# A change to a kernel

A Trainium2 kernel in Tile. Each change is traced through the code before it is run; then its result is given, and at the end why.

## The inputs

From the reference program:

~~~python
D_MODEL = 1024
BATCH = 1
SEQ = 1024
DEPTH = 1
PLE_DIM = 256
RMS_EPS = 1e-6
RWKV_HEADS = 8
RWKV_HEAD_DIM = 64
RWKV_WIDTH = RWKV_HEADS * RWKV_HEAD_DIM
DECAY_LORA = 64
AAA_LORA = 64
GATE_LORA = 128
GN_EPS = 64e-5
RWKV_COLS = 3 * RWKV_WIDTH + DECAY_LORA + AAA_LORA + GATE_LORA
DIFF_HEADS = 4
DIFF_HEAD_DIM = 64
DIFF_QK_WIDTH = DIFF_HEADS * 2 * DIFF_HEAD_DIM
DIFF_V_DIM = 2 * DIFF_HEAD_DIM
DIFF_V_WIDTH = DIFF_HEADS * DIFF_V_DIM
DIFF_COLS = 2 * DIFF_QK_WIDTH + DIFF_V_WIDTH
ROPE_THETA = 10000.0
Q_BLOCK = 128
GATE_COLS = 2 * D_MODEL
IN_COLS = RWKV_COLS + DIFF_COLS + GATE_COLS
N_GROUPS = 4
EXPERTS_PER_GROUP = 8
N_EXPERTS = N_GROUPS * EXPERTS_PER_GROUP
TOP_K = 2
EXPERT_FF = 512
ROW_BLOCK = 128
kernel_name = 'hybrid_rwkv7_diffattn_hmoe_block'
~~~

The reference program's inputs, by name, type and shape:

~~~text
x: float32 [1, 1024, 1024]
p: float32 [1, 1, 1024, 256]
norm_mix: float32 [1, 1024]
w_in: float32 [1, 1024, 5376]
rwkv_mu: float32 [1, 1792]
rwkv_w0: float32 [1, 512]
rwkv_w2: float32 [1, 64, 512]
rwkv_a0: float32 [1, 512]
rwkv_a2: float32 [1, 64, 512]
rwkv_g2: float32 [1, 128, 512]
rwkv_k_k: float32 [1, 512]
rwkv_k_a: float32 [1, 512]
rwkv_r_k: float32 [1, 8, 64]
rwkv_ln_w: float32 [1, 512]
rwkv_ln_b: float32 [1, 512]
q_norm: float32 [1, 64]
k_norm: float32 [1, 64]
lambda_q1: float32 [1, 64]
lambda_k1: float32 [1, 64]
lambda_q2: float32 [1, 64]
lambda_k2: float32 [1, 64]
subln_w: float32 [1, 128]
w_branch_rwkv: float32 [1, 512, 1024]
w_branch_diff: float32 [1, 512, 1024]
w_out: float32 [1, 1024, 1024]
norm_ffn: float32 [1, 1024]
w_group: float32 [1, 1024, 4]
b_group: float32 [1, 4]
w_expert_router: float32 [1, 1024, 32]
b_expert_router: float32 [1, 32]
w_gate: float32 [1, 32, 1024, 512]
w_up: float32 [1, 32, 1024, 512]
w_down: float32 [1, 32, 512, 1024]
norm_ple: float32 [1, 1024]
w_ple_gate: float32 [1, 1024, 1024]
w_ple_proj: float32 [1, 256, 1024]
~~~

## The kernel

This version passes the check below. Parts that the changes do not touch are left out, as marked.

~~~python
import math
from contextlib import ExitStack
from itertools import chain
import concourse.bass as bass
import concourse.tile as tile
from concourse import mybir
import concourse._compat as _compat
def _warn_once_fixed(msg, *args, **kwargs):
    pass
_compat.warn_once_per_call_stack = _warn_once_fixed
_compat.log.warn_once_per_call_stack = _warn_once_fixed
try:
    bass.log.warn_once_per_call_stack = _warn_once_fixed
except Exception:
    pass
F32 = mybir.dt.float32
F32R = mybir.dt.float32r
I32 = mybir.dt.int32
AF = mybir.ActivationFunctionType
OP = mybir.AluOpType
AX = mybir.AxisListType
PSUM = bass.MemoryType.PSUM
DRAM = bass.MemoryType.DRAM
S = 1024
D = 1024
NT = S // 128
KT = D // 128
W = 512
RC = 1792
DC = 1536
NH = 8
EPS = 1e-6
GN_EPS = 64e-5
NEG = -3.0e38
C0 = math.exp(-0.5)
LAM_INIT = 0.8 - 0.6
NE = 32
FF = 512
def bcast_rows(ap, n, parts=128, off=0):
    return bass.AP(tensor=ap.tensor, offset=ap.offset + off, ap=[[0, parts], [1, n]])
class Kern:
    def __init__(self, ctx, tc, A, out, dbg=None):
        self.ctx, self.tc, self.nc, self.A, self.out = ctx, tc, tc.nc, A, out
        self.dbg = dbg or {}
        self.pcv = 3
        self.atn, self.w1gap, self.w1n, self.fln = 2.6, 4, 1.5, 0.6
    def pool(self, name, bufs=1, space=None, ctx=None, side="left"):
        kw = {"reuse_waits": "tile", "side": side} if space is None else {"space": space}
        return (ctx or self.ctx).enter_context(self.tc.tile_pool(name=name, bufs=bufs, **kw))
    def mm3(self, ps, lh, ll, rh, rl, start, stop):
        mm = self.nc.tensor.matmul
        mm(ps, lh, rh, start=start, stop=False)
        mm(ps, lh, rl, start=False, stop=False)
        mm(ps, ll, rh, start=False, stop=stop)
    def split(self, hi, lo, src, scale=None):
        nc = self.nc
        if scale is None:
            nc.scalar.activation(hi, src, AF.Copy)
            nc.vector.tensor_tensor(lo, src, hi.bitcast(F32), op=OP.subtract)
        else:
            nc.scalar.activation(hi, src, AF.Copy, scale=scale)
            nc.vector.scalar_tensor_tensor(lo, src, scale, hi.bitcast(F32), op0=OP.mult, op1=OP.subtract)
    def rsqrt(self, pool, x, n, tag):
        nc = self.nc
        y = pool.tile([128, n], F32, name=tag + "y", tag=tag + "y")
        t = pool.tile([128, n], F32, name=tag + "t", tag=tag + "t")
        yi, xi = y.bitcast(I32), x.bitcast(I32)
        nc.vector.tensor_scalar(yi, xi, 1, None, op0=OP.arith_shift_right)
        nc.vector.tensor_scalar(yi, yi, -1.0, float(0x5F3759DF), op0=OP.mult, op1=OP.add)
        for _ in range(3):
            nc.vector.tensor_mul(t, y, y)
            nc.vector.scalar_tensor_tensor(t, t, -0.5, x, op0=OP.mult, op1=OP.mult)
            nc.vector.scalar_tensor_tensor(y, t, 1.5, y, op0=OP.add, op1=OP.mult)
        return y
    def consts(self):
        nc, A = self.nc, self.A
        cp = self.pool("consts")
        self.cp = cp
        jp = cp.tile([128, 128], F32, name="jp")
        nc.gpsimd.iota(jp, pattern=[[1, 128]], base=0, channel_multiplier=-1,
                       allow_small_or_imprecise_dtypes=True)
        self.jp = jp
        ident = cp.tile([128, 128], F32, name="ident")
        nc.vector.tensor_scalar(ident, jp, 0.0, None, op0=OP.is_equal)
        self.ident = ident
        self.mask = cp.tile([128, 512], F32, name="gmask")
        for b in range(4):
            nc.vector.tensor_scalar(self.mask[:, b * 128:(b + 1) * 128], jp, 0.0, None,
                                    op0=OP.is_ge if b % 2 else OP.is_gt)
    def wkv_consts(self, cp):
        nc, A = self.nc, self.A
        jp = self.jp
        pidx = cp.tile([128, 1], F32, name="pidx")
        nc.gpsimd.iota(pidx, pattern=[[0, 1]], base=0, channel_multiplier=1,
                       allow_small_or_imprecise_dtypes=True)
        self.ht = cp.tile([128, 2], F32, name="ht")
        nc.vector.tensor_scalar(self.ht[:, 0:1], pidx, 64.0, -C0, op0=OP.is_ge, op1=OP.mult)
        nc.vector.tensor_scalar(self.ht[:, 1:2], pidx, 64.0, -C0, op0=OP.is_lt, op1=OP.mult)
        self.tmat = cp.tile([128, 128], F32, name="tmat")
        nc.vector.tensor_scalar(self.tmat, self.mask[:, 128:256], -C0, None, op0=OP.mult)
        nc.vector.tensor_scalar(self.tmat, self.tmat, self.ht[:, 1:2], None, op0=OP.subtract)
        self.mu = cp.tile([128, RC], F32, name="mu")
        nc.sync.dma_start(self.mu, bcast_rows(A["rwkv_mu"], RC))
        self.wa0 = cp.tile([128, 2 * W], F32, name="wa0")
# ... lines 105 to 107 left out
        self.wa2 = cp.tile([128, W], F32, name="wa2")
        nc.sync.dma_start(self.wa2[:64], A["rwkv_w2"][0])
        nc.sync.dma_start(self.wa2[64:], A["rwkv_a2"][0])
        self.g2 = cp.tile([128, W], F32, name="g2")
        nc.sync.dma_start(self.g2, A["rwkv_g2"][0])
    def wkv_rows(self, cp, names):
        for nm in names:
            t = cp.tile([128, W], F32, name=nm)
            self.nc.sync.dma_start(t, bcast_rows(self.A["rwkv_" + nm], W))
            setattr(self, nm, t)
    def stage_a(self, q, mid):
        nc, A = self.nc, self.A
        nm = q.tile([128, D], F32, name="nmix")
        xs = []
        ss = q.tile([128, NT], F32, name="xss")
        sq = q.tile([128, D], F32, name="xsq")
        for t in range(NT):
            x = q.tile([128, D], F32, name=f"xt{t}")
            nc.sync.dma_start(x, A["x"][0, t * 128:(t + 1) * 128, :])
            xs.append(x)
            if t == 3:
                nc.sync.dma_start(nm, bcast_rows(A["norm_mix"], D))
                mid()
        for g in range(2):
            gs = slice(4 * g, 4 * g + 4)
            for t in range(4 * g, 4 * g + 4):
                nc.scalar.activation(sq, xs[t], AF.Square, accum_out=ss[:, t:t + 1])
# ... lines 135 to 140 left out
    def transpose_split(self, src, hi, lo, n, off):
        nc = self.nc
        for b in range(0, n, 4):
            ps = self.ps.tile([128, 4, 128], F32, name="tp", tag="sb"[b // 4], bufs=3)
            for i in range(4):
                nc.tensor.transpose(ps[:, i, :], src[:, (b + i) * 128:(b + i + 1) * 128], self.ident)
            self.split(hi[:, b:b + 4, off:off + 128], lo[:, b:b + 4, off:off + 128], ps)
    def load_w(self, src, c0, n):
        nc = self.nc
        hi = self.wp.tile([128, KT, 256], F32R, name="whi", bufs=2)
        lo = self.wp.tile([128, KT, 256], F32R, name="wlo", bufs=2)
        for b in range(2):
            raw = self.wp.tile([128, KT // 2, 256], F32, name="wraw", bufs=1)
            ks = slice(4 * b, 4 * b + 4)
            nc.sync.dma_start(raw, src[b * 512:(b + 1) * 512, c0:c0 + n].rearrange("(k p) n -> p k n", p=128))
            self.split(hi[:, ks], lo[:, ks], raw)
        return hi, lo
    def inproj_tok(self, w, dst, row0, dcol):
        nc = self.nc
        hi, lo = w
        for t2 in range(NT // 2):
            ps = self.ps.tile([128, 2, 256], F32, name="pj", tag="a", bufs=2)
# ... lines 163 to 169 left out
            ev = self.wp.tile([128, 2, 256], F32, name="pjev", bufs=2)
# ... lines 171 to 174 left out
    def rwkv_setup(self):
        nc = self.nc
        q = self.wk
        self.ln_w = q.tile([128, W], F32, name="ln_w")
        nc.sync.dma_start(self.ln_w, bcast_rows(self.A["rwkv_ln_w"], W))
        self.Sb = []
        for i in range(2):
            s = q.tile([128, 4, 128], F32, name=f"S{i}", tag=f"S{i}", bufs=1)
            nc.gpsimd.memset(s, 0.0)
            self.Sb.append(s)
        self.Xd, self.XdT = [], []
        for i in range(2):
            if i == 0:
                a = q.tile([128, NH, 128], F32, name=f"Xd{i}", tag=f"Xd{i}", bufs=1)
                nc.gpsimd.memset(a, 0.0)
                self.Xd.append(a)
            b = q.tile([128, NH, 128], F32, name=f"XT{i}", tag=f"XT{i}", bufs=1)
            nc.gpsimd.memset(b, 0.0)
            self.XdT.append(b)
    def rwkv_prep(self, c):
        nc, q = self.nc, self.wq
        T = lambda n, shape, bufs=1: q.tile(shape, F32, name=n, tag=n, bufs=bufs)
        R = lambda n: q.tile([128, W], F32, name=n, tag="row", bufs=self.rowb)
        P = T(f"P{c % 2}", [128, RC], 1)
        nc.sync.dma_start(P, self.prd[c * 128 + 1:c * 128 + 129, :])
        Q = T("Q", [128, RC], 1)
# ... lines 201 to 211 left out
        pl = self.ps.tile([128, 512], F32, name="pl", tag="b", bufs=3)
# ... lines 213 to 218 left out
        for i in range(2):
            pu = self.ps.tile([128, W], F32, name="pu", tag="s", bufs=3)
# ... lines 221 to 226 left out
        pg = self.ps.tile([128, W], F32, name="pg", tag="s", bufs=3)
# ... lines 228 to 231 left out
        pc = self.ps.tile([128, W], F32, name="pc", tag="s", bufs=3)
# ... lines 233 to 240 left out
        pt = self.ps.tile([128, 4, 2], F32, name="pt", tag="s", bufs=3)
# ... lines 242 to 259 left out
        be = R("be")
        ka = R("ka")
        nc.gpsimd.tensor_tensor(be, kk, a, op=OP.mult)
# ... lines 263 to 277 left out
        AR = T("AR", [128, 4, 2, 128])
        BK = T("BK", [128, 4, 2, 128])
        n = 0
        for dst, srcs in ((AR, (al, rh)), (BK, (be, ka))):
            for half in range(2):
                ps = self.ps.tile([128, 2, 2, 128], F32, name="ptr", tag="b", bufs=3)
                for pp in range(2):
                    pr = 2 * half + pp
                    for i in range(2):
                        nc.tensor.transpose(ps[:, pp, i, :], srcs[i][:, pr * 128:(pr + 1) * 128], self.ident)
                if n % 2 == 0:
                    nc.scalar.activation(dst[:, 2 * half:2 * half + 2], ps, AF.Copy)
                else:
                    nc.vector.tensor_copy(dst[:, 2 * half:2 * half + 2], ps)
                n += 1
        yield
        LT = T("LT", [128, NH, 128])
        for hb in range(2):
            ps = self.ps.tile([128, 4, 128], F32, name="pLT", tag="b", bufs=3)
# ... lines 297 to 301 left out
        for b in range(4):
            sl = slice(32 * b, 32 * b + 32)
            nc.sync.dma_start(self.ld[c, :, b].rearrange("h s t -> s h t"), LT[sl, :, sl])
        nc.scalar.dma_start(self.sp["LT"][c], LT)
        for nm, t in (("AR", AR), ("BK", BK)):
            nc.scalar.dma_start(self.sp[nm][c], t)
        for nm, t in (("be", be), ("ka", ka), ("v", v), ("vb", vb), ("g", g)):
            nc.scalar.dma_start(self.sp["rows"][c, :, self.spi[nm]], t)
    def rwkv_gram(self, c, R):
        nc, q = self.nc, self.wk
        T = lambda n, shape, bufs=1: q.tile(shape, F32, name=n, tag=n, bufs=bufs)
        AR = T("AR", [128, 4, 2, 128], 2)
        BK = T("BK", [128, 4, 2, 128], 1)
        nc.sync.dma_start(BK, self.sp["BK"][c])
        nc.sync.dma_start(AR, self.sp["AR"][c])
        rw = T("rows", [128, 3, W], 2)
        nc.sync.dma_start(rw, self.sp["rows"][c, :, :3])
        rw2 = T("rows2", [128, 2, W])
        nc.sync.dma_start(rw2, self.sp["rows"][c, :, 3:])
        XT = T("LT", [128, NH, 128], 1)
        nc.sync.dma_start(XT, self.sp["LT"][c])
        G = T("G", [128, NH, 3, 128], self.gb)
        R.update({nm: rw[:, i] if i < 3 else rw2[:, i - 3] for nm, i in self.spi.items()})
        R.update(AR=AR, G=G, LT=XT)
        yield
        for h in range(NH):
# ... lines 328 to 330 left out
            ps = self.ps.tile([128, 3, 128], F32, name="pG", tag="s", bufs=3)
# ... lines 332 to 336 left out
    def rwkv_inv(self, c4, q, tag, bufs):
        nc = self.nc
        T = lambda n, shape, bufs=1: q.tile(shape, F32, name=n, tag=n, bufs=bufs)
        cs = slice(4 * c4, 4 * c4 + 4)
        big = lambda: T(tag, [128, 2, W], bufs).rearrange("p a n -> p (a n)").rearrange("p (i j) -> p i j", i=32)
        L = big()
        nc.sync.dma_start(L, self.ld[cs].rearrange("c h b s t -> (c h b) s t"))
        X = big()
# ... lines 345 to 358 left out
    def rwkv_levels(self, c, R):
        nc, q = self.nc, self.wk
        T = lambda n, shape, bufs=1: q.tile(shape, F32, name=n, tag=n, bufs=bufs)
        LT = R["LT"]
        Xd, XT = self.Xd[0], self.XdT[c % 2]
        for b in range(4):
            sl = slice(32 * b, 32 * b + 32)
            nc.sync.dma_start(Xd[sl, :, sl], self.xd[c, :, b].rearrange("h i j -> i h j"))
            nc.vector.transpose(XT[sl, :, sl], Xd[sl, :, sl])
        yield
        mm = nc.tensor.matmul
        Q = T("Q32", [128, NH, 32])
        ps = self.ps.tile([128, NH, 32], F32, name="pQ", tag="s", bufs=3)
# ... lines 372 to 378 left out
        ps = self.ps.tile([128, 2, NH, 32], F32, name="pQ2", tag="s", bufs=3)
# ... lines 380 to 389 left out
        Q = T("Q64", [128, NH, 64])
        ps = self.ps.tile([128, NH, 64], F32, name="pQ3", tag="s", bufs=3)
# ... lines 392 to 396 left out
        ps = self.ps.tile([128, NH, 64], F32, name="pQ4", tag="s", bufs=3)
# ... lines 398 to 402 left out
    def rwkv_step(self, c, R):
        nc, q = self.nc, self.wk
        T = lambda n, shape, bufs=1: q.tile(shape, F32, name=n, tag=n, bufs=bufs)
        G, AR, v, be, ka = R["G"], R["AR"], R["v"], R["be"], R["ka"]
        XT = self.XdT[c % 2]
        So, Sn = self.Sb[c % 2], self.Sb[(c + 1) % 2]
        mm = nc.tensor.matmul
        ps = self.ps.tile([128, W], F32, name="pR", tag="b", bufs=3)
# ... lines 411 to 419 left out
        ps = self.ps.tile([128, W], F32, name="pS", tag="b", bufs=3)
# ... lines 421 to 425 left out
        if c < NT - 1:
            ps = self.ps.tile([128, 4, 128], F32, name="pD", tag="b", bufs=3)
            for pr in range(4):
                cs = slice(pr * 128, (pr + 1) * 128)
                mm(ps[:, pr, :], be[:, cs], sa[:, cs], start=True, stop=False)
                mm(ps[:, pr, :], ka[:, cs], v[:, cs], start=False, stop=True)
# ... lines 432 to 440 left out
    def rwkv_out(self, c, R):
        nc, q = self.nc, self.wk
        T = lambda n, shape, bufs=1: q.tile(shape, F32, name=n, tag=n, bufs=bufs)
# ... lines 444 to 446 left out
        py = self.ps.tile([128, W], F32, name="pY", tag="b", bufs=3)
        for pr in range(4):
            if c:
                mm(py[:, pr * 128:(pr + 1) * 128], AR[:, pr, 1, :], So[:, pr, :], start=True, stop=False)
            for h in (2 * pr, 2 * pr + 1):
                o = slice(h * 64, h * 64 + 64)
                mm(py[:, o], G[:, h, 0, :], sa[:, o], start=not c, stop=False)
                mm(py[:, o], G[:, h, 2, :], v[:, o], start=False, stop=not c or bool(h % 2))
# ... lines 455 to 457 left out
        nc.vector.tensor_reduce(mn, h3(py), axis=AX.X, op=OP.add)
# ... lines 459 to 474 left out
        ps = self.ps.tile([128, 4, 128], F32, name="tpo", tag="b", bufs=3)
        for i in range(4):
            nc.tensor.transpose(ps[:, i, :], y[:, i * 128:(i + 1) * 128], self.ident)
        cs = slice(c % 4 * 128, c % 4 * 128 + 128)
        self.split(hi[:, :, cs], lo[:, :, cs], ps)
        if "o_r" in self.dbg:
            nc.sync.dma_start(self.dbg["o_r"][c * 128:(c + 1) * 128, :], y)
        yield
    def attn_consts(self, cp):
        nc, A = self.nc, self.A
        self.cneg = cp.tile([128, 512], F32, name="cneg")
        nc.gpsimd.memset(self.cneg, 0.0)
        nc.vector.tensor_scalar(self.cneg[:, 384:512], self.jp, 0.0, NEG, op0=OP.is_gt, op1=OP.mult)
        cs = cp.tile([128, NT, 128], F32, name="cs", tag="at1", bufs=1)
        nc.sync.dma_start(cs, A["rope"].rearrange("(t p) n -> p t n", p=128))
        gq = cp.tile([128, 2, 64], F32, name="gq")
# ... lines 491 to 493 left out
        self.cg = cp.tile([128, NT, 2, 64], F32, name="cg")
        self.sgn = cp.tile([128, NT, 2, 64], F32, name="sgn")
# ... lines 496 to 502 left out
        lv = cp.tile([128, 4, 64], F32, name="lv")
        for i, nm in enumerate(("lambda_q1", "lambda_k1", "lambda_q2", "lambda_k2")):
            nc.sync.dma_start(lv[:, i], bcast_rows(A[nm], 64))
        lp = cp.tile([128, 2, 64], F32, name="lp")
        nc.vector.tensor_mul(lp[:, 0], lv[:, 0], lv[:, 1])
        nc.vector.tensor_mul(lp[:, 1], lv[:, 2], lv[:, 3])
        le = cp.tile([128, 2], F32, name="le")
        nc.vector.tensor_reduce(le, lp, axis=AX.X, op=OP.add)
        nc.scalar.activation(le, le, AF.Exp)
        self.nlam = cp.tile([128, 1], F32, name="nlam")
        nc.vector.tensor_sub(self.nlam, le[:, 1:2], le[:, 0:1])
        nc.vector.tensor_scalar(self.nlam, self.nlam, -LAM_INIT, None, op0=OP.add)
        self.sub = cp.tile([128, 128], F32, name="subw")
        nc.sync.dma_start(self.sub, bcast_rows(A["subln_w"], 128))
        nc.vector.tensor_scalar(self.sub, self.sub, 1.0 - LAM_INIT, None, op0=OP.mult)
    def attn_pre(self, h, b, qk):
        nc, q = self.nc, self.at
        T = lambda n, shape, bufs=1: q.tile(shape, F32, name=n, tag=n, bufs=bufs)
        fl = lambda x: x.rearrange("p t i n -> p (t i n)")
        g64 = lambda x: x.rearrange("p t i (c n) -> p (t i c) n", c=2)
        nf = "p t i n -> p (t i) n"
        ts = slice(4 * b, 4 * b + 4)
        x = qk[:, ts]
        for i in range(2):
# ... lines 527 to 548 left out
    def attn_stack(self, qk, st):
        nc, q = self.nc, self.at
        T = lambda n, shape, bufs=1, dt=F32: q.tile(shape, dt, name=n, tag=n, bufs=bufs)
        Q = [T(f"Qs{c}", [128, S], 1, F32R) for c in range(2)]
        KH = [T(f"Kh{c}", [128, S], 1, F32R) for c in range(2)]
        KL = [T(f"Kl{c}", [128, S], 1, F32R) for c in range(2)]
        st.update(Q=Q, KH=KH, KL=KL)
        for b in range(2):
            bs = slice(b * 512, (b + 1) * 512)
            for c in range(2):
                for i in range(2):
                    ps = self.ps.tile([128, 4, 128], F32, name="tpa", tag="b", bufs=3)
# ... lines 561 to 566 left out
                    if i == 0:
                        nc.scalar.activation(Q[c][:, bs], pf, AF.Copy)
                        lo = Q[c][64:128, bs]
                        nc.vector.tensor_tensor(lo, pf[64:128], lo.bitcast(F32), op=OP.subtract)
                    else:
                        self.split(KH[c][:, bs], KL[c][:, bs], pf)
                yield
    def attention(self):
        nc, q = self.nc, self.at
        T = lambda n, shape, bufs=1, dt=F32: q.tile(shape, dt, name=n, tag=n, bufs=bufs)
        def load(h):
            qk = T("qk", [128, NT, 2, 128])
            return qk, chain(self.attn_pre(h, 0, qk), self.attn_pre(h, 1, qk))
        qk, pre = load(0)
        yield from pre
        for h in range(4):
            st = {}
# ... lines 584 to 586 left out
            if h < 3:
                qk, pre = load(h + 1)
            oh = T("oh", [128, NT, 128], 1)
            os = T("os", [128, NT], 2)
            late = None
            for t in range(NT):
# ... lines 593 to 598 left out
                if t % 2:
                    advance(pre)
            self.attn_values(NT - 1, late, v, oh, os)
            for _ in pre:
                pass
            nc.vector.tensor_scalar(os, os, 1.0 / 128, EPS, op0=OP.mult, op1=OP.add)
# ... lines 605 to 612 left out
    def attn_scores(self, t, Q, KH, KL):
        nc, q = self.nc, self.at
        T = lambda n, shape, bufs=1: q.tile(shape, F32, name=n, tag=n, bufs=bufs)
# ... lines 616 to 618 left out
        for c in range(2):
            pss = []
            mx = T("mx", [128, 4], 6)
            for b in range(nb):
                w = min(512, n - b * 512)
                ps = self.ps.tile([128, 512], F32, name="sc", tag="s", bufs=3)
                qs, ks = slice(t * 128, (t + 1) * 128), slice(b * 512, b * 512 + w)
                nc.tensor.matmul(ps[:, :w], Q[c][:, qs], KH[c][:, ks], start=True, stop=False)
                nc.tensor.matmul(ps[:, :w], Q[c][:, qs], KL[c][:, ks], start=False, stop=True)
                if b < nb - 1:
                    nc.vector.tensor_reduce(mx[:, 0:1], ps[:, :w], axis=AX.X, op=OP.max)
                else:
                    nc.vector.tensor_tensor_reduce(ps[:, :w], ps[:, :w], self.cneg[:, 512 - w:], 1.0,
                                                   mx[:, 0:1] if b else NEG, OP.add, OP.max, mx[:, 1:2])
                pss.append((ps, w))
            nc.vector.tensor_scalar(mx[:, 1:2], mx[:, 1:2], -1.0, None, op0=OP.mult)
            p = T(f"pr{c}", [128, S], 2)
# ... lines 636 to 638 left out
            if nb == 2:
                nc.vector.tensor_add(mx[:, 2:3], mx[:, 2:3], mx[:, 3:4])
            pr.append(p)
            sm.append(mx[:, 2:3])
        rc = T("rc", [128, 2], 3)
        nc.vector.reciprocal(rc[:, 0:1], sm[0])
        nc.vector.reciprocal(rc[:, 1:2], sm[1])
        nc.vector.scalar_tensor_tensor(rc[:, 1:2], rc[:, 1:2], self.nlam, sm[0], op0=OP.mult, op1=OP.mult)
        nc.vector.scalar_tensor_tensor(pr[0][:, :n], pr[1][:, :n], rc[:, 1:2], pr[0][:, :n],
                                       op0=OP.mult, op1=OP.add)
        return pr[0], rc
    def attn_values(self, t, late, v, oh, os):
        nc, q = self.nc, self.at
        T = lambda n, shape, bufs=1: q.tile(shape, F32, name=n, tag=n, bufs=bufs)
# ... lines 653 to 655 left out
        for b in range(nb):
            m = min(4, t + 1 - 4 * b)
            ps = self.ps.tile([128, 4, 128], F32, name="tpb", tag="b", bufs=3)
# ... lines 659 to 662 left out
        po = self.ps.tile([128, 128], F32, name="po", tag="b", bufs=3)
# ... lines 664 to 668 left out
    def gates(self, w, b):
        nc = self.nc
        hi, lo = w
        for j in range(2):
            for half in range(2):
                ps = self.ps.tile([128, 512], F32, name="pg8", tag="a", bufs=2)
# ... lines 675 to 678 left out
                ev = self.wp.tile([128, 512], F32, name="pjev", bufs=2)
# ... lines 680 to 683 left out
    def branch(self, i, half, oT, md):
        nc, q = self.nc, self.bp
        T = lambda n, shape, bufs=1, dt=F32: q.tile(shape, dt, name=n, tag=n, bufs=bufs)
        w = self.A[("w_branch_rwkv", "w_branch_diff")[i]]
        for j in range(KT):
# ... lines 689 to 696 left out
            ps = self.ps.tile([128, 512], F32, name="pbr", tag="a", bufs=2)
            for k in range(4):
                self.mm3(ps, wh[:, k, :], wl[:, k, :], oT[0][:, k, :], oT[1][:, k, :], start=(k == 0), stop=(k == 3))
            if i:
                nc.vector.scalar_tensor_tensor(md[:, j, :], gt, 1.0, ps, op0=OP.add, op1=OP.mult)
            else:
                m = T("btm", [128, 512], 2)
                nc.vector.scalar_tensor_tensor(m, gt, 1.0, ps, op0=OP.add, op1=OP.mult)
                nc.gpsimd.tensor_tensor(md[:, j, :], md[:, j, :], m, op=OP.add)
            yield
    def branch_diff(self, half, pool, md):
        nc = self.nc
        oT = [pool.tile([128, 4, 512], F32R, name=f"od{z}", tag=f"od{z}", bufs=1) for z in "hl"]
        for t in range(4):
            o = self.bp.tile([128, W], F32, name="orow", tag="orow", bufs=2)
            nc.sync.dma_start(o, self.od[half * 512 + t * 128:half * 512 + (t + 1) * 128, :])
            ps = self.ps.tile([128, 4, 128], F32, name="tpd", tag="a", bufs=2)
            for i in range(4):
                nc.tensor.transpose(ps[:, i, :], o[:, i * 128:(i + 1) * 128], self.ident)
            cs = slice(t * 128, t * 128 + 128)
            self.split(oT[0][:, :, cs], oT[1][:, :, cs], ps)
            yield
        yield from self.branch(1, half, oT, md)
    def load_big(self, pool, src, hi, lo, tag):
        nc = self.nc
        for k in range(KT):
            raw = pool.tile([128, D], F32, name=tag, tag=tag, bufs=2)
            nc.sync.dma_start(raw, src[k * 128:(k + 1) * 128, :])
            self.split(hi[:, k, :], lo[:, k, :], raw)
    def moe_consts(self, cp):
        nc, A = self.nc, self.A
        self.nffn = cp.tile([128, D], F32, name="nffn")
        nc.sync.dma_start(self.nffn, bcast_rows(A["norm_ffn"], D))
        self.wr = cp.tile([128, KT, 36], F32, name="wr")
        nc.sync.dma_start(self.wr[:, :, 0:4], A["w_group"][0].rearrange("(k p) n -> p k n", p=128))
        nc.sync.dma_start(self.wr[:, :, 4:36], A["w_expert_router"][0].rearrange("(k p) n -> p k n", p=128))
        nfc = cp.tile([128, KT], F32, name="nfc")
        nc.sync.dma_start(nfc, A["norm_ffn"][0].rearrange("(k p) -> p k", p=128))
        nc.vector.tensor_tensor(self.wr, self.wr, nfc[:, :, None].to_broadcast([128, KT, 36]), op=OP.mult)
        self.br = cp.tile([128, 36], F32, name="br")
        nc.sync.dma_start(self.br[:, 0:4], bcast_rows(A["b_group"], 4))
        nc.sync.dma_start(self.br[:, 4:36], bcast_rows(A["b_expert_router"], 32))
        self.desc4 = cp.tile([128, 4], F32, name="desc4")
        nc.vector.tensor_scalar(self.desc4, self.io128[:, :4], -1.0, 4.0, op0=OP.mult, op1=OP.add)
        self.desc8 = cp.tile([128, 8], F32, name="desc8")
        nc.vector.tensor_scalar(self.desc8, self.io128[:, :8], -1.0, 8.0, op0=OP.mult, op1=OP.add)
        self.ustr = cp.tile([128, 128], F32, name="ustr")
        nc.vector.tensor_scalar(self.ustr, self.jp, 0.0, None, op0=OP.is_gt)
    def out_proj(self, t, md, mm, w_hi, w_lo):
        nc, q = self.nc, self.rp
        T = lambda n, shape, bufs=1, dt=F32: q.tile(shape, dt, name=n, tag=n, bufs=bufs)
        rows = slice(t * 128, (t + 1) * 128)
        x = T("x2", [128, D], 3)
        nc.sync.dma_start(x, self.A["x"][0, rows, :])
        m_hi = mm.tile([128, KT, 128], F32R, name="mhi", tag="mhi", bufs=2)
        m_lo = mm.tile([128, KT, 128], F32R, name="mlo", tag="mlo", bufs=2)
# ... lines 753 to 755 left out
        for b in range(2):
            ps = self.ps.tile([128, 512], F32, name="pox", tag="a", bufs=2)
            cs = slice(b * 512, (b + 1) * 512)
            for k in range(KT):
                self.mm3(ps, m_hi[:, k, o:o + 128], m_lo[:, k, o:o + 128], w_hi[:, k, cs], w_lo[:, k, cs],
                         start=(k == 0), stop=(k == KT - 1))
            nc.vector.tensor_add(x[:, cs], x[:, cs], ps)
        nc.sync.dma_start(self.x2d[rows, :], x)
        if "x2" in self.dbg:
            nc.sync.dma_start(self.dbg["x2"][rows, :], x)
        h2 = mm.tile([128, D], F32, name="h2", tag="h2", bufs=2)
        ss = T("rss", [128, 1], 2)
# ... lines 768 to 770 left out
        nc.vector.scalar_tensor_tensor(h2, x, r, self.nffn, op0=OP.mult, op1=OP.mult)
        nc.sync.dma_start(self.h2d[rows, :], h2)
        hT = mm.tile([128, KT, 128], F32, name="h2T", tag="h2T", bufs=2)
        for b in range(2):
            ps = self.ps.tile([128, 4, 128], F32, name="tpr", tag="b", bufs=3)
# ... lines 776 to 779 left out
        pl = self.ps.tile([128, 36], F32, name="plg", tag="b", bufs=3)
# ... lines 781 to 786 left out
        V = nc.vector
# ... lines 788 to 823 left out
        pp = self.ps.tile([128, 32], F32, name="ppos", tag="b", bufs=3)
        nc.tensor.matmul(pp, self.ustr, ms, start=True, stop=(t == 0))
        if t:
            nc.tensor.matmul(pp, self.ones, self.mrun, start=False, stop=True)
        tmp = T("ptmp", [128, 2, 32], 2)
        V.tensor_tensor(tmp, oh[:, t], pp[:, None, :].to_broadcast([128, 2, 32]), op=OP.mult)
        V.tensor_reduce(self.pos[:, t], tmp, axis=AX.X, op=OP.add)
        for i in range(2):
            rid = T("rid", [128, 1], 2)
            V.tensor_scalar(rid, self.tokid, 2.0, float(t * 256 + i + 1), op0=OP.mult, op1=OP.add)
            P = T("ponehot", [128, 128], 2)
            R = T("rtab", [128, 32], 2)
# ... lines 836 to 838 left out
        if t == 0:
            V.tensor_copy(self.mrun, ms)
        else:
            V.tensor_add(self.mrun, self.mrun, ms)
    def ids_of(self, ps, ids, nb):
        V = self.nc.vector
        f = self.rt.tile([128, 32], F32, name="tabf", tag="tabf", bufs=2)[:, :nb]
        V.tensor_scalar(f, ps, 0.5, 8192.0, op0=OP.is_le, op1=OP.mult)
        V.scalar_tensor_tensor(f, ps, -1.0, f, op0=OP.add, op1=OP.add)
        V.tensor_copy(ids[:, 0], f)
        V.tensor_scalar(ids[:, 1], ids[:, 0], 1, None, op0=OP.arith_shift_right)
    def overflow(self, q):
        nc, V = self.nc, self.nc.vector
        T = lambda n, shape, bufs=1, dt=F32: q.tile(shape, dt, name=n, tag=n, bufs=bufs)
        ps = self.ps.tile([128, 16], F32, name="ptov", tag="b", bufs=3)
        pc = self.ps.tile([128, 32], F32, name="pcnt", tag="b", bufs=3)
        nc.tensor.matmul(pc, self.ones, self.mrun, start=True, stop=True)
        cnt = T("cnt", [128, 32])
        V.tensor_copy(cnt, pc)
        nov = T("nov", [128, 2, 32])
        V.tensor_scalar(nov[:, 0], cnt, 128.5, None, op0=OP.is_ge)
        for j in range(2, 8):
            V.tensor_scalar(nov[:, 1], cnt, 128.0 * j + 0.5, None, op0=OP.is_ge)
            V.tensor_add(nov[:, 0], nov[:, 0], nov[:, 1])
        st = T("ovst", [128, 2, 32])
        V.tensor_copy(st[:, 0], nov[:, 0])
        cur = 0
        for sh in (1, 2, 4, 8, 16):
            V.tensor_copy(st[:, 1 - cur, :sh], st[:, cur, :sh])
            V.tensor_add(st[:, 1 - cur, sh:], st[:, cur, sh:], st[:, cur, :32 - sh])
            cur = 1 - cur
        eb = T("eb", [128, 16, 32])
        V.tensor_tensor(eb, st[:, cur][:, None, :].to_broadcast([128, 16, 32]),
                        self.io128[:, :16][:, :, None].to_broadcast([128, 16, 32]), op=OP.is_le)
        ebs = T("ebs", [128, 17])
        V.tensor_reduce(ebs[:, :16], eb, axis=AX.X, op=OP.add)
        V.tensor_scalar(ebs[:, :16], ebs[:, :16], float(NE - 1), None, op0=OP.min)
        V.tensor_copy(ebs[:, 16:17], st[:, cur, 31:32])
        V.tensor_copy(self.ebi, ebs)
        V.tensor_sub(st[:, cur], st[:, cur], nov[:, 0])
        start = st[:, cur]
        pos = self.pos.rearrange("p t i -> p (t i)")
        n = 2 * NT
        w = T("ovw", [128, 4, n])
        V.tensor_scalar(w[:, 0], pos, 127.5, None, op0=OP.is_ge)
        for j in range(2, 8):
            V.scalar_tensor_tensor(w[:, 0], pos, 128.0 * j - 0.5, w[:, 0], op0=OP.is_ge, op1=OP.add)
        V.scalar_tensor_tensor(w[:, 1], w[:, 0], -128.0, pos, op0=OP.mult, op1=OP.add)
        big = T("ovb", [128, n, 32])
        V.tensor_tensor(big, self.oh.rearrange("p t i e -> p (t i) e"),
                        start[:, None, :].to_broadcast([128, n, 32]), op=OP.mult)
        V.tensor_reduce(w[:, 2], big, axis=AX.X, op=OP.add)
        V.tensor_scalar(w[:, 3], w[:, 0], 0.5, None, op0=OP.is_le)
        V.scalar_tensor_tensor(w[:, 3], w[:, 3], -100.0, w[:, 2], op0=OP.mult, op1=OP.add)
        V.scalar_tensor_tensor(w[:, 3], w[:, 0], -1.0, w[:, 3], op0=OP.add, op1=OP.add)
        rid = T("rids", [128, n])
        nc.gpsimd.iota(rid, pattern=[[256, NT], [1, 2]], base=1, channel_multiplier=2,
                       allow_small_or_imprecise_dtypes=True)
        for m in range(n):
            P = T("ponehot", [128, 128], 2)
            R = T("rtab", [128, 16], 2)
            V.tensor_scalar(P, self.io128, w[:, 1, m:m + 1], None, op0=OP.is_equal)
            V.tensor_scalar(R, self.io128[:, :16], w[:, 3, m:m + 1], rid[:, m:m + 1], op0=OP.is_equal, op1=OP.mult)
            nc.tensor.matmul(ps, P, R, start=(m == 0), stop=(m == n - 1))
        self.ids_of(ps, self.ido, 16)
    def weights(self, e):
        return [self.A[n][0, e] for n in ("w_gate", "w_up", "w_down")]
    def wdma(self, src, k, kn, cn, tag="ewr"):
        p, n = (self.ep, self.prb) if tag == "ewp" else (self.xp, self.rawb if tag == "ewr" else 1)
        raw = p.tile([128, kn * cn], F32, name=tag, tag=tag, bufs=n)
        self.nc.sync.dma_start(raw.rearrange("p (k n) -> p k n", n=cn), src[k * 128:(k + kn) * 128, :]
                               .rearrange("(k p) n -> p k n", p=128))
        return raw
    def wload(self, src, k, kn, cn, raw=None, pre="e"):
        q = self.xp
        if raw is None:
            raw = self.wdma(src, k, kn, cn, pre + "wr")
        n = self.hib if pre == "e" else 1
        hi = q.tile([128, kn * cn], F32R, name=pre + "wh", tag=pre + "wh", bufs=n)
        lo = q.tile([128, kn * cn], F32R, name=pre + "wl", tag=pre + "wl", bufs=n)
        self.split(hi, lo, raw)
        return [a.rearrange("p (k n) -> p k n", n=cn) for a in (hi, lo)]
    def chunks(self, weights, parts=1):
        wg, wu, wd = weights
        kn = 4 // parts
        up = [(w, k, kn, FF) for k in range(0, KT, kn) for w in (wg, wu)]
        return up + [(wd, k, kn // 2, D) for k in range(0, 4, kn // 2)]
    def expert_block(self, rid, tid, weights, nodep=None, raws=(), pre="e", parts=1):
        nc, q = self.nc, self.xp
        nb = 2
        T = lambda n, shape, bufs=1, dt=F32: q.tile(shape, dt, name="e" + n, tag="e" + n, bufs=bufs)
# ... lines 930 to 936 left out
        for b in range(2):
            ps = self.ps.tile([128, 4, 128], F32, name="tpx", tag="b", bufs=3)
# ... lines 939 to 941 left out
            self.split(xh[:, 4 * b:4 * b + 4, :], xl[:, 4 * b:4 * b + 4, :], ps)
        ch = self.chunks(weights, parts)
        raws = list(raws) + [None] * (len(ch) - len(raws))
        raws = iter(raws)
        ws = iter(ch)
        def nextw():
            got = next(raws)
            if isinstance(got, list):
                next(ws)
                return got
            return self.wload(*next(ws), got, pre)
        pg = self.ps.tile([128, 512], F32, name="peg", tag="a", bufs=2)
        pu = self.ps.tile([128, 512], F32, name="peu", tag="a", bufs=2)
# ... lines 955 to 964 left out
        ps = self.ps.tile([128, 4, 128], F32, name="tpy", tag="b", bufs=3)
# ... lines 966 to 971 left out
        py = [self.ps.tile([128, 512], F32, name="pey", tag="s", bufs=3) for _ in range(2)]
        kn = 2 // parts
        for n in range(2 * parts):
            hi, lo = nextw()
            for b in range(2):
                for i in range(kn):
                    k = n * kn + i
                    cs = slice(b * 512, (b + 1) * 512)
                    self.mm3(py[b], ah[:, k, :], alo[:, k, :], hi[:, i, cs], lo[:, i, cs],
                             start=(k == 0), stop=(k == 3))
# ... lines 982 to 985 left out
        if nodep is not None:
            for s in nodep:
                self.tc.declare_no_dep(st.ins, s.ins, reason="rows of other assignments")
            nodep.append(st)
    def overflow_loop(self):
        nc, tc, A = self.nc, self.tc, self.A
        n = nc.values_load(self.ebi[0:1, 16:17], min_val=0, max_val=15)
        with tc.For_i(0, n, 1) as i:
            e = nc.values_load(self.ebi[0:1, bass.ds(i, 1)], engines=[mybir.EngineType.SP],
                               min_val=0, max_val=NE - 1)
            nc.vector.tensor_copy(self.idc, self.ido[:, :, bass.ds(i, 1)].rearrange("p a b -> p (a b)"))
            ws = [A[nm][0, bass.ds(e, 1)].rearrange("o k n -> (o k) n") for nm in ("w_gate", "w_up", "w_down")]
            self.expert_block(self.idc[:, 0:1], self.idc[:, 1:2], ws, pre="o", parts=2)
    def ple_proj(self, pool):
        nc, A = self.nc, self.A
        T = lambda n, shape, bufs=2, dt=F32: self.bp.tile(shape, dt, name=n, tag=n, bufs=bufs)
        wh, wl = [pool.tile([128, 2, D], F32R, name=f"od{z}", tag=f"od{z}", bufs=1) for z in "hl"]
        for k in range(2):
            for b in range(2):
                raw = T("braw", [128, 512])
                cs = slice(b * 512, (b + 1) * 512)
                nc.sync.dma_start(raw, A["w_ple_proj"][0, k * 128:(k + 1) * 128, cs])
                self.split(wh[:, k, cs], wl[:, k, cs], raw)
        yield
        for t in range(NT):
            rows = slice(t * 128, (t + 1) * 128)
            p = T("orow", [128, 256])
            nc.sync.dma_start(p, A["p"][0, 0, rows, :])
            ps = self.ps.tile([128, 2, 128], F32, name="tpp", tag="a", bufs=2)
            for i in range(2):
                nc.tensor.transpose(ps[:, i, :], p[:, i * 128:(i + 1) * 128], self.ident)
            ph = T("bwh", [128, 2, 128], 2, F32R)
            pl = T("bwl", [128, 2, 128], 2, F32R)
            self.split(ph, pl, ps)
            for b in range(2):
                cs = slice(b * 512, (b + 1) * 512)
                o = T("btm", [128, 512])
                ps = self.ps.tile([128, 512], F32, name="ppp", tag="a", bufs=2)
                for k in range(2):
                    self.mm3(ps, ph[:, k, :], pl[:, k, :], wh[:, k, cs], wl[:, k, cs], start=(k == 0), stop=(k == 1))
                nc.scalar.activation(o, ps, AF.Copy)
                nc.scalar.dma_start(self.ppd[rows, cs], o)
                yield
    def final(self, t, w):
        nc, pool = self.nc, self.xp
        T = lambda n, shape, bufs=1, dt=F32: pool.tile(shape, dt, name=n, tag=n, bufs=bufs)
        rows = slice(t * 128, (t + 1) * 128)
        x = T("eye", [128, D], 2)
        nc.sync.dma_start(x, self.x2d[rows, :])
        y = T("ewr", [128, 2 * D], self.rawb).rearrange("p (k n) -> p k n", k=2)
        nc.sync.dma_start(y, self.yd[t * 256:(t + 1) * 256, :].rearrange("(p k) n -> p k n", k=2))
        pp = self.ep.tile([128, D], F32, name="fp", tag="ewp", bufs=self.prb)
        nc.sync.dma_start(pp, self.ppd[rows, :])
        for i in range(2):
            nc.vector.scalar_tensor_tensor(x, y[:, i], self.wt[:, t, i:i + 1], x, op0=OP.mult, op1=OP.add)
        if "x3" in self.dbg:
            nc.sync.dma_start(self.dbg["x3"][rows, :], x)
        h = self.xg[t % 2]
        ss = T("fss", [128, 1], 2)
        nc.scalar.activation(h, x, AF.Square, accum_out=ss)
        nc.vector.tensor_scalar(ss, ss, 1.0 / D, EPS, op0=OP.mult, op1=OP.add)
        r = self.rsqrt(pool, ss, 1, "fr")
        nc.vector.scalar_tensor_tensor(h, x, r, self.nple, op0=OP.mult, op1=OP.mult)
        hh = T("exh", [128, KT, 128], 2, F32R)
        hl = T("exl", [128, KT, 128], 2, F32R)
        for b in range(2):
            ps = self.ps.tile([128, 4, 128], F32, name="tpf", tag="b", bufs=3)
            for i in range(4):
                k = 4 * b + i
                nc.tensor.transpose(ps[:, i, :], h[:, k * 128:(k + 1) * 128], self.ident)
            self.split(hh[:, 4 * b:4 * b + 4, :], hl[:, 4 * b:4 * b + 4, :], ps)
        for b in range(2):
            cs = slice(b * 512, (b + 1) * 512)
            ps = self.ps.tile([128, 512], F32, name="pfg", tag="a", bufs=2)
            for k in range(KT):
                hi, lo = w[k // 2]
                self.mm3(ps, hh[:, k, :], hl[:, k, :], hi[:, k % 2, cs], lo[:, k % 2, cs],
                         start=(k == 0), stop=(k == KT - 1))
            s = T("eac", [128, FF], 2)
            nc.scalar.activation(s, ps, AF.Sigmoid)
            nc.vector.tensor_mul(s, s, pp[:, cs])
            nc.vector.tensor_add(x[:, cs], x[:, cs], s)
        nc.sync.dma_start(self.out[rows, :], x)
def advance(g):
    return next(g, StopIteration) is not StopIteration
def rope_const():
    import numpy as np
    inv = (np.float32(10000.0) ** (-np.arange(0, 64, 2, dtype=np.float32) / np.float32(64))).astype(np.float32)
    ang = np.arange(S, dtype=np.float32)[:, None] * inv[None, :]
    c, s = np.cos(ang), np.sin(ang)
    return np.ascontiguousarray(np.concatenate([c, c, -s, s], axis=1).astype(np.float32))
def CONSTS():
    return {"rope": rope_const()}
def build(tc, A, out, dbg=None):
    with ExitStack() as ctx:
        K = Kern(ctx, tc, A, out, dbg)
        nc = tc.nc
        K.ps = K.pool("psum", 1, PSUM)
        dr = K.pool("dram", 1, DRAM)
        dt = lambda n, shape, d=F32: dr.tile(shape, d, name=n)
        K.prd = dt("prd", [S + 1, RC])
        K.pdd = dt("pdd", [S, DC])
        K.ld = dt("ld", [NT, NH, 4, 32, 32])
        K.xd = dt("xd", [NT, NH, 4, 32, 32])
        K.sp = {"LT": dt("spLT", [NT, 128, NH, 128]), "AR": dt("spAR", [NT, 128, 4, 2, 128]), "BK": dt("spBK", [NT, 128, 4, 2, 128]),
                "rows": dt("sprows", [NT, 128, 5, W])}
        K.spi = {"v": 0, "be": 1, "ka": 2, "vb": 3, "g": 4}
        K.gd = dt("gd", [2 * D, S])
        K.od = dt("od", [S, W])
        K.x2d = dt("x2d", [S, D])
        K.h2d = dt("h2d", [S, D])
        K.yd = dt("yd", [2 * S, D])
        K.ppd = dt("ppd", [S, D])
        K.consts()
        rt = K.pool("rt")
        K.rt = rt
        K.oh = rt.tile([128, NT, 2, NE], F32, name="oh_all")
        K.wt = rt.tile([128, NT, 2], F32, name="wt")
        K.pos = rt.tile([128, NT, 2], F32, name="pos")
        K.mrun = rt.tile([128, NE], F32, name="mrun")
        K.ids = rt.tile([128, 2, 32], I32, name="ids")
        K.ido = rt.tile([128, 2, 16], I32, name="ido")
        K.idc = rt.tile([128, 2], I32, name="idc")
        K.ebi = rt.tile([128, 17], I32, name="ebi")
        K.hd = rt.tile([128, NT, 4, 2], F32, name="hd")
        K.io128 = rt.tile([128, 128], F32, name="io128")
        nc.gpsimd.iota(K.io128, pattern=[[1, 128]], base=0, channel_multiplier=0,
                       allow_small_or_imprecise_dtypes=True)
        K.ones = rt.tile([128, 128], F32, name="ones")
        nc.vector.memset(K.ones, 1.0)
        K.tokid = rt.tile([128, 1], F32, name="tokid")
        nc.gpsimd.iota(K.tokid, pattern=[[0, 1]], base=0, channel_multiplier=1,
                       allow_small_or_imprecise_dtypes=True)
        win = A["w_in"][0]
        L, R = ExitStack(), ExitStack()
        LP = ExitStack()
        hp = K.pool("hT", ctx=LP)
        K.hT_hi = [hp.tile([128, KT, 512], F32R, name=f"hh{i}") for i in range(2)]
        K.hT_lo = [hp.tile([128, KT, 512], F32R, name=f"hl{i}") for i in range(2)]
        K.wp = K.pool("wp", ctx=LP)
# ... lines 1126 to 1128 left out
        with ExitStack() as cx:
            sa = K.pool("sa", ctx=cx, side="right")
            K.stage_a(sa, lambda: ws.append(K.load_w(win, RC, 256)))
        wc = ExitStack()
        K.wkv_consts(K.pool("wc", ctx=wc, side="right"))
        K.at = K.pool("at", ctx=R, side="right")
        K.attn_consts(K.at)
        def dense():
            for n, (kind, b) in enumerate(order):
                if n + 1 < len(order):
                    k2, b2 = order[n + 1]
                    ws.append(K.load_w(win, col[k2] + b2 * 256, 256))
                if kind == "r":
                    g = K.inproj_tok(ws[n], K.prd, 1, b * 256)
                elif kind == "d":
                    g = K.inproj_tok(ws[n], K.pdd, 0, b * 256)
                else:
                    g = K.gates(ws[n], b)
                for _ in g:
                    yield
        def w1():
# ... lines 1150 to 1152 left out
            zt = K.wq.tile([128, RC], F32, name="Q", tag="Q", bufs=1)
# ... lines 1154 to 1156 left out
            while nxt < NT or live:
                if step % K.w1gap == 0 and nxt < NT:
                    live.append((nxt, K.rwkv_prep(nxt)))
                    nxt += 1
                for item in list(live):
                    if not advance(item[1]):
                        live.remove(item)
                        if item[0] in (3, 7):
                            live.append((-1, K.rwkv_inv(item[0] // 4, K.wq, "ua", 3)))
                step += 1
                yield
        def w2():
            Rs = [{} for _ in range(NT)]
            front = lambda c: chain(K.rwkv_gram(c, Rs[c]), K.rwkv_levels(c, Rs[c]))
            for c in range(-1, NT + 1):
                gs = [K.rwkv_step(c, Rs[c]) if 0 <= c < NT else iter(()),
                      K.rwkv_out(c - 1, Rs[c - 1]) if c > 0 else iter(()),
                      front(c + 1) if c + 1 < NT else iter(())]
                while any([advance(g) for g in gs]):
                    yield c
        def pump(g, n):
            K.credit += n
            while K.credit >= 1:
                K.credit -= 1
                if not advance(g):
                    return False
            return True
        gen, n, K.credit = K.attention(), 0, 0
        for _ in dense():
# ... lines 1186 to 1202 left out
        md = [mdp.tile([128, KT, 512], F32, name=f"md{i}") for i in range(2)]
        ob = [K.pool("ob1", ctx=B1, side="right")]
        K.bp = K.pool("bp", ctx=B1, side="right")
        ob.insert(0, K.pool("ob0", ctx=B2, side="right"))
        K.orT = [[ob[i].tile([128, 4, 512], F32R, name=f"or{i}{z}") for z in "hl"] for i in range(2)]
        K.gb = 2
        K.wk = K.pool("wk", ctx=LP)
# ... lines 1210 to 1212 left out
        K.credit = 0
        for c in w2():
            if not pump(fill, K.fln) and c >= 5:
                fill, late = late, iter(())
        for _ in chain(fill, late):
            pass
        LP.close()
        B2.close()
        K.ep = K.pool("ep")
        wop = K.pool("wop", ctx=L)
        w_hi = wop.tile([128, KT, D], F32R, name="woh")
        w_lo = wop.tile([128, KT, D], F32R, name="wol")
        K.load_big(wop, A["w_out"][0], w_hi, w_lo, "wor")
        K.prb = 5
        raws = [K.wdma(*ch, tag="ewp") for ch in K.chunks(K.weights(0))[:K.prb]]
        for _ in K.branch(0, 1, K.orT[1], md[1]):
            pass
        B1.close()
        K.rp = K.pool("rp", ctx=R, side="right")
        K.moe_consts(K.rp)
        K.ptab = K.ps.tile([128, NE], F32, name="ptab", tag="s", bufs=3)
        prev = iter(())
        for t in range(NT):
            g = K.out_proj(t, md[t // 4], K.rp, w_hi, w_lo)
            advance(g)
            advance(prev)
            prev = g
        advance(prev)
        K.ids_of(K.ptab, K.ids, 32)
        L.close()
        R.close()
        K.xp = K.pool("xp", ctx=L)
        K.rawb, K.hib = 4, 4
        K.xg = [K.xp.tile([128, D], F32, name=f"xg{i}") for i in range(2)]
        K.nblk = 0
        for t in K.xg:
            nc.gpsimd.memset(t, 0.0)
        ch = K.chunks(K.weights(0)) + K.chunks(K.weights(1))
        raws += [K.wdma(*c) for c in ch[K.prb:K.prb + K.rawb]]
        K.overflow(K.xp)
        for i in range(K.pcv):
            raws[i] = K.wload(*ch[i], raws[i])
            raws.append(K.wdma(*ch[len(raws)], tag="ewp" if i < K.prb else "ewr"))
        K.overflow_loop()
        nodep = []
        for e in range(NE):
            K.expert_block(K.ids[:, 0, e:e + 1], K.ids[:, 1, e:e + 1], K.weights(e), nodep, raws[:6])
            raws = raws[6:]
        K.nple = K.xp.tile([128, D], F32, name="nple", tag="owr", bufs=1)
        nc.sync.dma_start(K.nple, bcast_rows(A["norm_ple"], D))
        w = [K.wload(A["w_ple_gate"][0], 2 * i, 2, D) for i in range(4)]
        for t in range(NT):
            K.final(t, w)
        L.close()
_INS = ["x", "p", "norm_mix", "w_in", "rwkv_mu", "rwkv_w0", "rwkv_w2", "rwkv_a0", "rwkv_a2", "rwkv_g2",
        "rwkv_k_k", "rwkv_k_a", "rwkv_r_k", "rwkv_ln_w", "rwkv_ln_b", "q_norm", "k_norm",
        "lambda_q1", "lambda_k1", "lambda_q2", "lambda_k2", "subln_w", "w_branch_rwkv",
        "w_branch_diff", "w_out", "norm_ffn", "w_group", "b_group", "w_expert_router",
        "b_expert_router", "w_gate", "w_up", "w_down", "norm_ple", "w_ple_gate", "w_ple_proj"]
def kernel(**inputs):
    import numpy as np
    import concourse.bacc as bacc
    from concourse.bass_utils import run_bass_kernel_spmd
    nc = bacc.Bacc("TRN2", target_bir_lowering=False, num_devices=1)
    arrays, args = {}, {}
    for name in _INS:
        arrays[name] = np.ascontiguousarray(inputs[name])
    arrays.update(CONSTS())
    for name, a in arrays.items():
        args[name] = nc.dram_tensor(f"in_{name}_dram", a.shape, mybir.dt.from_np(a.dtype), kind="ExternalInput").ap()
    out = nc.dram_tensor("out_0_dram", (S, D), F32, kind="ExternalOutput").ap()
    with tile.TileContext(nc, schedule_with_timeline_sim=True) as tc:
        build(tc, args, out)
    r = run_bass_kernel_spmd(nc, [{f"in_{n}_dram": a for n, a in arrays.items()}], core_ids=[0])
    return r.results[0]["out_0_dram"].reshape(1, S, D)
~~~

## The check

Each version is built for the chip and then run in the instruction-level simulator with its race detector on. The run must end, and the outputs must be finite and agree with the reference within bounds. A version can fail by a data race, a semaphore race, a deadlock, NaN or inf, wrong values, a read of memory that it has not written, or a refusal by the build. The simulator fills memory that was never written with NaN and refuses most reads of bytes that still belong to an earlier tile. Tile gives a tile its slot at its first write; tiles of one tag take their slots in the order in which the code first writes them, while other ready work may be reordered; a deadlock over slots is found when the kernel is built.

## Change 1, to the kernel above

~~~diff
--- before.py
+++ after.py
@@ -1026,16 +1026,18 @@
                 nc.scalar.activation(o, ps, AF.Copy)
                 nc.scalar.dma_start(self.ppd[rows, cs], o)
                 yield
-    def final(self, t, w):
+    def final_load(self, t):
+        rows = slice(t * 128, (t + 1) * 128)
+        xp = self.ep.tile([128, 2, D], F32, name="fxp", tag="ewp", bufs=self.prb)
+        self.nc.sync.dma_start(xp[:, 0], self.x2d[rows, :])
+        self.nc.sync.dma_start(xp[:, 1], self.ppd[rows, :])
+        return xp[:, 0], xp[:, 1]
+    def final(self, t, w, x, pp):
         nc, pool = self.nc, self.xp
         T = lambda n, shape, bufs=1, dt=F32: pool.tile(shape, dt, name=n, tag=n, bufs=bufs)
         rows = slice(t * 128, (t + 1) * 128)
-        x = T("eye", [128, D], 2)
-        nc.sync.dma_start(x, self.x2d[rows, :])
         y = T("ewr", [128, 2 * D], self.rawb).rearrange("p (k n) -> p k n", k=2)
         nc.sync.dma_start(y, self.yd[t * 256:(t + 1) * 256, :].rearrange("(p k) n -> p k n", k=2))
-        pp = self.ep.tile([128, D], F32, name="fp", tag="ewp", bufs=self.prb)
-        nc.sync.dma_start(pp, self.ppd[rows, :])
         for i in range(2):
             nc.vector.scalar_tensor_tensor(x, y[:, i], self.wt[:, t, i:i + 1], x, op0=OP.mult, op1=OP.add)
         if "x3" in self.dbg:
@@ -1249,20 +1251,19 @@
             nc.gpsimd.memset(t, 0.0)
         ch = K.chunks(K.weights(0)) + K.chunks(K.weights(1))
         raws += [K.wdma(*c) for c in ch[K.prb:K.prb + K.rawb]]
-        K.overflow(K.xp)
-        for i in range(K.pcv):
-            raws[i] = K.wload(*ch[i], raws[i])
-            raws.append(K.wdma(*ch[len(raws)], tag="ewp" if i < K.prb else "ewr"))
-        K.overflow_loop()
         nodep = []
         for e in range(NE):
             K.expert_block(K.ids[:, 0, e:e + 1], K.ids[:, 1, e:e + 1], K.weights(e), nodep, raws[:6])
             raws = raws[6:]
+            if e == 3:
+                K.overflow(K.xp)
         K.nple = K.xp.tile([128, D], F32, name="nple", tag="owr", bufs=1)
         nc.sync.dma_start(K.nple, bcast_rows(A["norm_ple"], D))
         w = [K.wload(A["w_ple_gate"][0], 2 * i, 2, D) for i in range(4)]
+        pre = [K.final_load(t) for t in range(K.prb)]
+        K.overflow_loop()
         for t in range(NT):
-            K.final(t, w)
+            K.final(t, w, *(pre[t] if t < K.prb else K.final_load(t)))
         L.close()
 _INS = ["x", "p", "norm_mix", "w_in", "rwkv_mu", "rwkv_w0", "rwkv_w2", "rwkv_a0", "rwkv_a2", "rwkv_g2",
         "rwkv_k_k", "rwkv_k_a", "rwkv_r_k", "rwkv_ln_w", "rwkv_ln_b", "q_norm", "k_norm",
~~~

### Trace

1. The diff, in order.
   - `final` loses its own loads of `x` (tag `eye`) and `pp` (tag `ewp`). It now takes `x, pp` as arguments.
   - New `final_load` makes one `[128, 2, D]` tile under `ewp` in `self.ep`, with two DMAs from `x2d` and `ppd`.
   - `build` drops the pre-conversion loop (`pcv`), so `raws` is shorter.
   - `K.overflow(K.xp)` moves to after expert 3 (tags `cnt`, `nov`, `ovst` and others, PSUM tag `b`).
   - `K.overflow_loop()` moves to after all experts, after `K.nple`, after the four `w` loads and after `pre`.
   - The last loop uses `pre[t]` for t < 5, and `final_load(t)` otherwise.

2. Does the shorter `raws` still pair chunks with the right weights? `chunks` with parts=1 gives kn=4: k=0 and k=4 for each of gate and up make 4, plus `wd` at k=0 and k=2, so 6 per expert. `raws` holds chunks 0..4 (`ewp`) and `ch[5:9]` (`ewr`), 9 in all. Expert 0 takes `raws[:6]`, chunks 0..5. Expert 1 takes chunks 6, 7 and 8, its own first three, and `[None] * (len(ch) - len(raws))` adds three Nones. `next(ws)` then runs alongside, and `wload` loads the missing chunks 3, 4 and 5. Expert 2 gets six Nones. The `isinstance(got, list)` branch is simply not taken. Pairing is intact.

3. Slots of `ewr` and `ewh` in the expert phase: `ewr` has 4, filled by chunks 5..8. Expert 0's split of chunk 5 frees one; expert 1's chunk 3 is the fifth `ewr` tile and takes it. `ewh`/`ewl` have 4 slots each, now filled only inside the blocks, in consumption order. Nothing there is held for a later reader.

4. Is the `ewp` tile the right size? A chunk is 4*512 = 2048 floats, or 2*1024 = 2048; `fxp` is 2*1024 = 2048 floats, 8 KiB. The five old tiles are read by expert 0's splits, before any `fxp` write in program order. `pre` then fills all five slots. `final_load(5)` is evaluated after `final(0)` to `final(4)` are traced, so tile 5 waits for tile 0, whose last reader is `final(0)`'s output DMA and its multiplications with `pp`. That chain moves. Both halves of each tile are written by DMA before `final` reads them; `x2d` and `ppd` were filled in earlier phases.

5. Does `overflow` at e == 3 have its inputs? `mrun`, `pos`, `oh`, `io128` and `ones` live in `rt` and are finished by `out_proj`; `ptov` and `pcnt` use tag `b` with 3 bufs. `pc` is first written first and released by `V.tensor_copy(cnt, pc)`. `ps` is first written by the m=0 matmul and released in `ids_of`. Expert 4's `tpx` tiles come after it in tag order, with two slots left meanwhile. `ido` and `ebi` are ready long before the loop. No circular wait appears.

6. Order on `yd`: overflow blocks call `expert_block` with `nodep=None`, so their scatters keep their dependencies on the expert scatters, and `final` reads `yd` after the loop. The scatter lines themselves are left out, so nothing more is taken from them.

7. What is alive across the loop now? Three groups are written in the lines just above it and read after it: the five `fxp` tiles in `ewp`, the four `hi`/`lo` pairs of `w` (all 4 slots of `ewh` and `ewl`), and `K.nple`. Does the loop body need any of those slots? It calls
   `self.expert_block(self.idc[:, 0:1], self.idc[:, 1:2], ws, pre="o", parts=2)`.
   With no raws, `nextw` calls `self.wload(*next(ws), None, "o")`. That takes `hi`, `lo` from `owh`, `owl` with n=1: not `ewh`/`ewl`. The raw comes from `self.wdma(src, k, kn, cn, "owr")`. In `wdma`, a tag other than `ewp` or `ewr` gives `p, n = self.xp, 1`, so the raw tile is tag `owr` in `K.xp` with one slot. `ewp` is not touched.

8. Who else holds `owr`? A line before the loop is
   `K.nple = K.xp.tile([128, D], F32, name="nple", tag="owr", bufs=1)`,
   followed by `nc.sync.dma_start(K.nple, bcast_rows(A["norm_ple"], D))`. That is the same pool, the same tag and one slot. Size agrees: parts=2 gives kn=2, 2*512 = 1024 floats, equal to D. Before the change, `overflow_loop` was traced first, so its last `owr` raw was dead when `nple` took the slot. Now `nple` is first written before the loop's raw tiles.

9. When is `nple` released? Its readers are in `final`: `nc.vector.scalar_tensor_tensor(h, x, r, self.nple, ...)` for t = 0..7, all after the loop. So `nple` keeps the only `owr` slot until `final(7)`. The first raw in the loop body, chunk (wg, 0, 2, 512), needs that slot for its DMA.

10. Could something break the ring? Reordering cannot put the loop's raw first: tiles of one tag are first written in code order, and `nple` comes first. Nor can `final` run before the loop: `final(t)` reads `yd`, which the loop's blocks write, and it is traced after the loop. So the raw waits for `nple`'s release, the release waits for `final(7)`, and `final` waits for the loop to end. The loop's trip count is a run-time value, but the body is traced once whatever its value, so the slot request exists in every build.

11. Weighing. The data pairing, the `ewp` sizes, the PSUM use and the input order close. The `owr` ring is certain on every schedule and arises at slot allocation, before any simulated run, ahead of any numerical or race concern. The forecast is a deadlock over the `owr` slot, found while the kernel is built.

Verdict before the run: it deadlocks (chance of passing: 3 in 100).

### Result

The version deadlocked.

~~~text
DeadlockException: Deadlock detected!
Tile fxp_17399 (needed by I-17400, InstDMACopy from kernel.py::1032) is waiting for a slot of tag 'ewp' of pool 'ep' (bufs=5); all of that tag's slots are held by fxp_16682, fxp_16685, fxp_16688, fxp_16691, fxp_16694.
Tile owr_16755 (needed by I-16711, BassTileLoopBlock from kernel.py::993) is waiting for a slot of tag 'owr' (without tag= or offset=, a tile's tag is its name) of pool 'xp' (bufs=1); all of that tag's slots are held by nple_16656.
If the tiles on a line above must be live at the same time, raise bufs= for their tag or give some of them another tag.
  line 1285, in kernel: with tile.TileContext(nc, schedule_with_timeline_sim=True) as tc:
~~~

## Trying a fix

Steps 8 to 10 found this: `nple_16656` holds the one `owr` slot of pool `xp` that `owr_16755`, in the loop block, needs. `fxp_17399` waits behind it, since `final(0)` cannot free a slot. Writing `nple` after the loop needs no extra space.

~~~diff
--- before.py
+++ after.py
@@ -1258,9 +1258,9 @@
             if e == 3:
                 K.overflow(K.xp)
-        K.nple = K.xp.tile([128, D], F32, name="nple", tag="owr", bufs=1)
-        nc.sync.dma_start(K.nple, bcast_rows(A["norm_ple"], D))
         w = [K.wload(A["w_ple_gate"][0], 2 * i, 2, D) for i in range(4)]
         pre = [K.final_load(t) for t in range(K.prb)]
         K.overflow_loop()
+        K.nple = K.xp.tile([128, D], F32, name="nple", tag="owr", bufs=1)
+        nc.sync.dma_start(K.nple, bcast_rows(A["norm_ple"], D))
         for t in range(NT):
             K.final(t, w, *(pre[t] if t < K.prb else K.final_load(t)))
~~~

The loop's raws take `owr` first and are dead when `nple` takes it, as in the passing kernel. `w` and the five `fxp` tiles stay live across the loop, but its raws and weights use `owr`, `owh` and `owl`. `fxp` tile 5 then waits only for `final(0)`. No tile or byte is added. The remaining risk is the moved loop itself, whose block has left-out lines and whose scatters now follow all 32 experts. Chance of passing: 88 in 100.

The patched version passed the check.

The run confirms that the ring on `owr` is gone and that no second fault follows in the check; the patched version was not run on a chip. The patch cures the fault for the check. It gives up the load of `nple` ahead of the loop; `w` and the five `pre` tiles are still loaded ahead. A tag of its own for `nple` would also break this ring, at 4 KiB more per partition; no run tested it, nor whether the space is there.

## Why change 1 failed

Rule, from "The check" and the error: tiles of one tag take slots in the order in which the code first writes them, and a held slot comes free only after its tile's last use. So a tile with a reader that must wait for a block must not hold the last slot of a tag that the block needs. Before the change, `K.overflow_loop()` stood above `K.nple`, so the loop's raws were finished with the slot first.

On a chip. The build stops while the instructions are being ordered, so no program exists and nothing reaches a chip.

The trace in hindsight. Steps 7 to 10 decide the case and hold. Step 4 is right that tile 5 waits for tile 0 and `final(0)`, but its "That chain moves" is false for the failing version: `final(0)` is behind the blocked loop, so no `ewp` slot comes free. In the patched version the chain does move. Step 10's "`final(t)` reads `yd`, which the loop's blocks write" rests on scatter lines that are left out; tracing order and the message support it. The patched version keeps the shorter `raws` of step 2 and the `overflow` call at `e == 3` of step 5, and it passed, which bears out both.

To carry over. When a block is moved past the allocation of a long-lived tile, list every tag the block takes, including those built from a prefix such as `pre + "wr"`, and check whether that tile holds one of their slots until after the block.
